# A change to a kernel

A Trainium2 kernel in Tile. Each change is traced through the code before it is run; then its result is given, and at the end why.

## The inputs

From the reference program:

~~~python
D_MODEL = 1024
BATCH = 1
SEQ = 512
DEPTH = 2
N_MIXERS = 2
N_HEADS = 16
HEAD_DIM = D_MODEL // N_HEADS
Q_BLOCK = 128
SSM_GROUP = 16
N_GROUPS = D_MODEL // SSM_GROUP
STATE = 64
D_FF = ((8 * D_MODEL // 3 + 127) // 128) * 128
CONV_W = 3
N_ATTN = (DEPTH + 1) // 2
N_SSM = DEPTH // 2
EPS = 1e-6
DT_MIN = 1e-3
DT_MAX = 1e-1
kernel_name = "hybrid_stickbreak_s5_convffn_adaln"
_drawn_inputs = setup_inputs
def setup_inputs(seed: int = 0) -> dict:
    key = jax.random.key(seed)
    ks = iter(jax.random.split(key, 40))
    nrm = lambda shape, std: jax.random.normal(next(ks), shape, jnp.float32) * std
    D, G, P, H, F = D_MODEL, N_GROUPS, STATE, SSM_GROUP, D_FF
    n_idx = jnp.arange(P, dtype=jnp.float32)
    inp = {}
    inp["x"] = nrm((BATCH, SEQ, D), 1.0)
    inp["c"] = nrm((BATCH, D), 1.0)
    inp["norm_mix"] = 1.0 + nrm((DEPTH, D), 0.02)
    inp["norm_ffn"] = 1.0 + nrm((DEPTH, D), 0.02)
    inp["w_mod"] = nrm((DEPTH, D, 6 * D), 0.5 * D ** -0.5)
    inp["b_mod"] = nrm((DEPTH, 6 * D), 0.02)
    inp["w_qkv"] = nrm((N_ATTN, D, 3 * D), D ** -0.5)
    inp["w_o_attn"] = nrm((N_ATTN, D, D), D ** -0.5)
    inp["w_in_ssm"] = nrm((N_SSM, D, D), D ** -0.5)
    inp["a_re"] = -0.5 + nrm((N_SSM, G, P), 0.01)
    inp["a_im"] = math.pi * n_idx + nrm((N_SSM, G, P), 0.01)
    inp["log_dt"] = jax.random.uniform(next(ks), (N_SSM, G), jnp.float32,
                                       math.log(DT_MIN), math.log(DT_MAX))
    inp["b_re"] = nrm((N_SSM, G, P, H), (2 * H) ** -0.5)
    inp["b_im"] = nrm((N_SSM, G, P, H), (2 * H) ** -0.5)
    inp["c_re"] = nrm((N_SSM, G, H, P), (2 * P) ** -0.5 * 4.0)
    inp["c_im"] = nrm((N_SSM, G, H, P), (2 * P) ** -0.5 * 4.0)
    inp["d_skip"] = nrm((N_SSM, D), 1.0)
    inp["w_glu"] = nrm((N_SSM, D, D), D ** -0.5)
    inp["b_glu"] = nrm((N_SSM, D), 0.02)
    inp["w_o_ssm"] = nrm((N_SSM, D, D), D ** -0.5)
    inp["w_up"] = nrm((DEPTH, D, 2 * F), D ** -0.5)
    inp["conv_w"] = nrm((DEPTH, CONV_W, 2 * F), CONV_W ** -0.5)
    inp["conv_b"] = nrm((DEPTH, 2 * F), 0.02)
    inp["w_down"] = nrm((DEPTH, F, D), F ** -0.5)
    inp["norm_out"] = 1.0 + nrm((D,), 0.02)
    inp["w_fin"] = nrm((D, 2 * D), 0.5 * D ** -0.5)
    inp["b_fin"] = nrm((2 * D,), 0.02)
    return inp
def setup_inputs(seed=0):
    import zlib
    import numpy as np
    out = dict(_drawn_inputs(seed))
    spreads = {}
    factors = {'norm_mix': 8.0,
     'norm_ffn': 7.087,
     'a_re': 64.0,
     'b_im': 2.688,
     'c_im': 2.677,
     'b_glu': 64.0,
     'conv_b': 7.45,
     'norm_out': 8.333,
     'b_re': 2.978,
     'c_re': 2.949,
     'b_fin': 2.902}
    for name, (base, spread) in spreads.items():
        noise = np.random.default_rng([zlib.crc32(name.encode()), seed]).standard_normal(out[name].shape)
        drawn = base * np.exp(spread * noise) if base else spread * noise
        out[name] = __import__('jax').numpy.asarray(drawn.astype(out[name].dtype))
    for name, factor in factors.items():
        out[name] = (out[name] * factor).astype(out[name].dtype)
    return out
~~~

## The kernel

This version passes the check below. Parts that the changes do not touch are left out, as marked.

~~~python
import math
from contextlib import ExitStack, contextmanager
import concourse.bass as bass
import concourse.tile as tile
from concourse import mybir
F32 = mybir.dt.float32
F32R = mybir.dt.float32r
BF16 = mybir.dt.bfloat16
I32 = mybir.dt.int32
AF = mybir.ActivationFunctionType
ALU = mybir.AluOpType
PSUM = bass.MemoryType.PSUM
DRAM = bass.MemoryType.DRAM
P = 128
T = 512
D = 1024
KD = D // P
F = 2816
NF = F // P
NH = 16
HD = 64
NG = 64
NPAIR = NG // 2
GROUPS = (8, 8, 6)
CH = 8
NC = T // CH
EPS = 1e-6
NW = 5
MIDK = 1
STATK = 0
HEADK = 6
HEADS = (1, 2)
HEADB = (3, 2)
HEADW = (4, 8, 11, 13)
UPRE = 12
NACC = 6
NIDLE = (7, 4, 4)
USTG = (6, 7)
BGU = 2
PACE = 12.0
NHOLD = 2
APIN = 7
FILL = (4, 7, 10, 14)
FILL0 = (8, 10, 12, 14)
FILL7 = (6, 9, 12, 15)
TST = (0, 2, 3)
FINK = 5
FINV = 1
FINA = 8
FINS = 8
FINT = 1
FINL = 1
FORD = (0, 1, 2, 3, 4, 5, 6, 7)
FINC = 512
NGLU = 5
NU = 4
NPRE = 3
KPRE = 5
NWT = 4
MIDN = 2
TAIL = 3
DUP = 's'
QK = 'kq'
BGA = 5
ZM = ((1, 0), (1, 1), (3, 0), (3, 1))
OMB = 9
TAUX = 7
_COLS = [("c0", KD), ("norm_mix", 2 * KD), ("norm_ffn", 2 * KD), ("b_mod", 96), ("norm_out", KD),
         ("b_fin", 16), ("b_glu", KD), ("conv_w", 2 * 3 * 2 * NF), ("conv_b", 2 * 2 * NF),
         ("d_skip", KD), ("log_dt", NPAIR), ("a_re", NPAIR), ("a_im", NPAIR)]
_OFF = {}
# ... lines 72 to 75 left out
NSMALL = _n
NMOD = _OFF["conv_w"]
OUT_SHAPE = (2, D * T // 2)
def trunk(tc, I, out, tap=lambda *a: None):
    with ExitStack() as ctx:
        _trunk(ctx, tc, I, out, tap)
def _trunk(ctx, tc, I, out, tap):
    nc = tc.nc
    V, S, G, PE, SP = nc.vector, nc.scalar, nc.gpsimd, nc.tensor, nc.sync
    def pool(name, bufs=1, **kw):
        return ctx.enter_context(tc.tile_pool(name=name, bufs=bufs, **kw))
# ... lines 87 to 91 left out
    mm = pool("mm", 6, space=PSUM)
    aux = pool("aux", 2, space=PSUM)
    dram = pool("dram", space=DRAM)
    def bank(p=None, name="ps"):
        p = p or mm
        return p.tile([P, 512], F32, tag="b", name=name)
    x = [xp.tile([P, T], F32, tag=f"x{k}", name=f"x{k}") for k in range(KD)]
    small = cp.tile([P, NSMALL], F32, tag="small", name="small")
    consts = cp.tile([P, 272], F32, tag="consts", name="consts")
    gctx = ExitStack()
    gvp = gctx.enter_context(tc.tile_pool(name="gemv", bufs=1, side="right"))
    cact = gvp.tile([P, D], F32, tag="cact", name="cact")
    crow = wp.tile([P, D], F32, tag="wraw", bufs=3, name="crow")[0:1, :]
# ... lines 105 to 107 left out
    ident = consts[:, 0:128]
    maskf = consts[:, 128:256]
    delta = consts[:, 256:272]
    ones = cp.tile([P, P], F32, tag="ones", name="ones")
    V.memset(ones, 1.0)
    epst = cp.tile([P, 1], F32, tag="epst", name="epst")
    V.memset(epst, EPS)
    maskb = cp.tile([P, T], BF16, tag="maskb", name="maskb")
    def sm(name, i=0, n=KD):
        o = _OFF[name] + i
        return small[:, o:o + n]
    pin = {"head": []}
    line = {}
    def follow(eng, fn):
        with tc.issue_after(line[eng].ins) if eng in line else ExitStack():
            line[eng] = fn()
        return line[eng]
    def load_w(src, n=D, name="w", own=None, lined=False):
        raw = wp.tile([P, D], F32, tag="wraw", bufs=3, name=name + "_r")
# ... lines 127 to 134 left out
        if own:
            wh, wl = (own.tile([P, D], F32R, tag=name + g, name=name + g) for g in ("_h", "_l"))
        else:
            wh = wp.tile([P, D], F32R, tag="wH", bufs=NW, name=name + "_h")
            wl = wp.tile([P, D], F32R, tag="wL", bufs=NW, name=name + "_l")
# ... lines 140 to 144 left out
    def mm3(ps, lhs, rhs, start, stop, pinned=False):
        (ah, al), (bh, bl) = lhs, rhs
        ins = PE.matmul(ps, ah, bh, start=start, stop=False)
        if pinned:
            tc.keep_in_program_order(ins)
        PE.matmul(ps, ah, bl, start=False, stop=False)
        PE.matmul(ps, al, bh, start=False, stop=stop)
    def head_w(srcs, nm):
        hx = ExitStack()
        own = hx.enter_context(tc.tile_pool(name=f"hw{nm}", bufs=1, side="right", reuse_waits="tile"))
        return hx, [load_w(src, name=f"{nm}{q}", own=own if q < 2 else None) for q, src in enumerate(srcs)]
    def wk(w, k):
        if isinstance(w[0], list):
            return tuple(half[k // 4][:, k % 4 * P:(k % 4 + 1) * P] for half in w)
        return w[0][:, k * P:(k + 1) * P], w[1][:, k * P:(k + 1) * P]
    raw = cp.tile([P, 112], F32, tag="modraw", name="modraw")
    mod = cp.tile([P, 112], F32, tag="mod", name="mod")
    G.memset(raw, 0.0)
    def gemv_step(col, pinned=True, w=None, load=True, lined=False):
        if w is None:
            w = gvp.tile([P, D], F32, tag="wg", bufs=2, name=f"wg{col}")
        if load:
            SP.dma_start(w, I["w_modT"][col * P:(col + 1) * P, :])
        mul = lambda: V.scalar_tensor_tensor(w, w, 1.0, cact, ALU.mult, ALU.mult, accum_out=raw[:, col:col + 1])
        ins = follow("V", mul) if lined else mul()
        if pinned and not lined:
            tc.keep_in_program_order(ins)
    def gemv_fin(col, n=KD):
        b = sm("b_mod", col, n) if col < 96 else sm("b_fin", col - 96, n)
        V.tensor_tensor(mod[:, col:col + n], raw[:, col:col + n], b, ALU.add)
    def mcol(l, v, j):
        return l * 48 + v * 8 + j
# ... lines 177 to 181 left out
    def bg(n, pinned=True, lined=False):
        while n > 0 and bgq:
            c, f = bgq.pop(0)
            if c is None:
                gemv_fin(f)
            else:
                gemv_step(c, pinned, lined=lined)
                n -= 1
        if bgq and bgq[0][0] is None:
            gemv_fin(bgq.pop(0)[1])
    def scale_of(name, l, base):
        a = cp.tile([P, KD], F32, tag=f"A{name}{l}", name=f"A{name}{l}")
        V.scalar_tensor_tensor(a, mod[:, base:base + KD], 1.0, sm(name, l * KD), ALU.add, ALU.mult)
        return a
    HALF = (slice(0, T // 2), slice(T // 2, T))
    FULL = slice(0, T)
    def new_acc():
        return np_.tile([P, T], F32, tag="acc", bufs=1, name="acc")
    def acc_sq(acc, k, cr=FULL):
        if k == 0:
            S.activation(acc[:, cr], x[0][:, cr], AF.Square)
        else:
            sq = np_.tile([P, T], F32, tag="sq", bufs=2, name="sq")
            S.activation(sq[:, cr], x[k][:, cr], AF.Square)
            V.tensor_tensor(acc[:, cr], acc[:, cr], sq[:, cr], ALU.add)
    def rstd_new(acc):
        return dict(acc=acc, ps=bank(aux, "stat"), dg=np_.tile([P, T], F32, tag="dg", bufs=1, name="dg"), bc={})
    def pe_pin(ins):
        tc.keep_in_program_order(ins)
    def sqrt_table():
        warm = np_.tile([P, 64], F32, tag="warm", bufs=1, name="warm")[:, 0:1]
        tc.keep_in_program_order(S.activation(warm, ones[:, 0:1], AF.Sqrt))
    def rstd_y(R, cr, pinned=False, more=(), between=lambda: None):
# ... lines 215 to 224 left out
        v, sd, y, t = (np_.tile([P, 4], F32, tag=g, bufs=2, name=g)[:, :t1 - t0] for g in ("nv", "nsd", "ny", "ntm"))
# ... lines 226 to 232 left out
    def rstd_stat(R, cr, pinned=False):
        t0, t1 = cr.start // P, cr.stop // P
        dg = R["dg"]
        y = rstd_y(R, cr, pinned)
        for i in range(t0, t1):
            ins = V.tensor_scalar(dg[:, i * P:(i + 1) * P], ident, y[:, i - t0:i - t0 + 1], None, ALU.mult)
        return ins
    def rstd_bc(R, cr, pl, pinned=False):
        bc = bank(pl, "rbc")
        ins = PE.matmul(bc[:, cr], ones, R["dg"][:, cr], start=True, stop=True)
        if pinned:
            pe_pin(ins)
        R["bc"][cr.start] = bc
    def new_h():
        hh = [hp_.tile([P, T], F32R, tag=f"hH{k}", name=f"hH{k}") for k in range(KD)]
        hl = [hp_.tile([P, T], F32R, tag=f"hL{k}", name=f"hL{k}") for k in range(KD)]
        return hh, hl
    def half_cols(ap, cr):
        return ap.rearrange("p (j c) -> p j c", j=CH)[:, :, cr.start // CH:cr.stop // CH]
    def norm_tile(h, k, bc, a, b, cr=FULL, pinned=False, first=None, mid=None):
        n = cr.stop - cr.start
        t = np_.tile([P, T], F32, tag="nt1", bufs=2, name="nt1")[:, :n]
        u = np_.tile([P, T], F32, tag="nt2", bufs=1, name="nt2")[:, :n]
# ... lines 256 to 288 left out
    def behind_head(pins=None):
        with ExitStack() as st:
            for ins in pin["head"][-1] if pins is None else pins:
                st.enter_context(tc.issue_after(ins.ins))
            yield
    def resid(mt, ps, gate, cr, acc2, perm, lined=False):
        xs, pv = x[mt][:, cr], ps[:, cr]
        if perm:
            xs = xs.rearrange("p (c j) -> p j c", j=CH)
            pv = half_cols(ps, cr)
        add = lambda: V.scalar_tensor_tensor(xs, pv, gate, xs, ALU.mult, ALU.add)
        follow("V", add) if lined else add()
        if acc2 is not None:
            acc_sq(acc2, mt, cr)
    def out_proj(wsrc, rhs, gcol, acc2, nm, tail=TAIL, perm=False, n=D, after=lambda: None, part=(), last=None, head=None, getw=None, step=lambda: None, early={}):
# ... lines 304 to 307 left out
        def cols(ap, cr):
            return half_cols(ap, cr) if perm and cr != FULL else ap[:, cr]
        def run(ps, w, cr, mid={}, k0=0, pinned=False):
            for k in range(k0, nk):
                if k in mid:
                    mid[k]()
                mm3(cols(ps, cr), wk(w, k), (cols(rhs[k][0], cr), cols(rhs[k][1], cr)), k == 0, k == nk - 1, k in mid or pinned)
        def gate(mt):
            return mod[:, gcol + mt:gcol + mt + 1]
# ... lines 317 to 338 left out
        R = rstd_new(acc2)
# ... lines 340 to 356 left out
    def up_src(l, i, s):
        r = (l * 2 * NF + 2 * i + s) * P
        return I["w_up"][r:r + P, :]
    def ffn(l, R, prep=None, last=None, hook=lambda: None):
# ... lines 361 to 364 left out
        with ExitStack() as fc:
            fp = fc.enter_context(tc.tile_pool(name=f"ffn{l}", bufs=1, reuse_waits="tile"))
# ... lines 367 to 373 left out
            def split_next(lined=True):
                if todo:
                    src, n, nm = todo.pop(0)
                    made.append(load_w(src, n=n, name=nm, lined=lined))
            def take():
                if not made:
                    split_next(False)
                return made.pop(0)
            def conv(i, s, ps):
                mt = s * NF + i
                ca = fp.tile([P, T], F32, tag=f"ca{s}", bufs=2, name=f"ca{s}")
                cw = _OFF["conv_w"] + l * 3 * 2 * NF + mt
                cb = _OFF["conv_b"] + l * 2 * NF + mt
                tapw = [small[:, cw + q * 2 * NF:cw + q * 2 * NF + 1] for q in range(3)]
                follow("S", lambda: S.activation(ca, ps, AF.Identity, bias=small[:, cb:cb + 1], scale=tapw[2]))
                for q in (1, 2):
                    follow("V", lambda: V.scalar_tensor_tensor(ca[:, q:], ps[:, :T - q], tapw[2 - q], ca[:, q:], ALU.mult, ALU.add))
                return ca
            def unit_out(i, j, pss, nxt=lambda: None):
# ... lines 393 to 396 left out
                m = fp.tile([P, T], F32, tag="gm", bufs=1, name="gm")
                follow("V", lambda: V.tensor_tensor(m, cg, cv, ALU.mult))
                nxt()
                gh = fp.tile([P, T], F32R, tag=f"gH{j}", name=f"gH{i}")
                gl = fp.tile([P, T], F32R, tag=f"gL{j}", name=f"gL{i}")
# ... lines 402 to 407 left out
            def pace(us):
                credit[0] += us
                while credit[0] >= PACE:
                    credit[0] -= PACE
                    step()
# ... lines 413 to 442 left out
                def after():
                    if l == 0 and gi < 2:
                        bg(1, lined=True)
                    pace(5.4)
# ... lines 447 to 458 left out
    def attention(acc, late):
        with ExitStack() as av_, ExitStack() as ac:
            vp = av_.enter_context(tc.tile_pool(name="attnv", bufs=1, reuse_waits="tile"))
            otile = lambda i, nm: vp.tile([P, T], F32, tag=f"o{i}", name=nm)
            wgs = vp.tile([P, 4, D], F32, tag="vn", name="wgs")
            def wload(v, k):
                c = mcol(0, v, k)
                pe_pin(SP.dma_start(wgs[:, (2 * k + 1 - v) % 4, :], I["w_modT"][c * P:(c + 1) * P, :]))
# ... lines 467 to 470 left out
            a = cp.tile([P, KD], F32, tag="Amix0", name="Amix0")
            def loads(k):
                for v in (1, 0):
                    wload(v, k)
                raw = wp.tile([P, D], F32, tag="wraw", bufs=3, name=f"wv{k}_r")
                pin["load"] = SP.dma_start(raw, I["w_v"][k * P:(k + 1) * P, :])
                pe_pin(pin["load"])
                return raw
            def high(k):
                w = [wp.tile([P, D], F32R, tag=f"w{g.upper()}", bufs=NW, name=f"wv{k}_{g}") for g in "hl"]
                pe_pin(S.activation(w[0], raws[k], AF.Copy))
                return w
            def gv(v, k):
                gemv_step(mcol(0, v, k), True, wgs[:, (2 * k + 1 - v) % 4, :], False)
                c = mcol(0, v, k)
                pe_pin(S.activation(mod[:, c:c + 1], raw[:, c:c + 1], AF.Identity, bias=sm("b_mod", c, 1)))
                if v:
                    gain(k)
            def gain(k):
                wn = sm("norm_mix", k, 1)
                pe_pin(S.activation(a[:, k:k + 1], mod[:, mcol(0, 1, k):mcol(0, 1, k) + 1], AF.Identity, bias=wn, scale=wn))
            def prods(k, w):
                for i in vo:
                    nb, tt = divmod(i, 4)
                    mm3(vb[i], (h[0][k][:, tt * P:(tt + 1) * P], h[1][k][:, tt * P:(tt + 1) * P]),
                        (w[0][:, nb * 512:(nb + 1) * 512], w[1][:, nb * 512:(nb + 1) * 512]), k == 0, k == KD - 1, k == 0)
            R = rstd_new(acc)
            R["bc"] = {0: bank(aux, "rbc"), T // 2: bank(name="rbc")}
            rb = np_.tile([P, T], F32, tag="sq", bufs=2, name="rb")
            gv(1, 0)
            spare = bank(name="spare")
            def idle(n):
                for q in range(n):
                    pe_pin(PE.matmul(spare[:, :P], ones, ones, start=True, stop=True))
# ... lines 505 to 512 left out
            raw0 = wp.tile([P, D], F32, tag="wraw", bufs=3, name="wv0_r")
            pe_pin(SP.dma_start(raw0, I["w_v"][0:P, :]))
            wv0 = [wp.tile([P, D], F32R, tag=f"w{g.upper()}", bufs=NW, name=f"wv0_{g}") for g in "hl"]
            def high0(q):
                cs = slice(q * 512, (q + 1) * 512)
                pe_pin(S.activation(wv0[0][:, cs], raw0[:, cs], AF.Copy))
            def low0(q):
                cs = slice(q * 512, (q + 1) * 512)
                if q == 0:
                    high0(1)
                pe_pin(V.tensor_tensor(wv0[1][:, cs], raw0[:, cs], wv0[0][:, cs].bitcast(F32), ALU.subtract))
            high0(0)
            gv(0, 0)
            h = new_h()
            vo = (0, 1, 4, 5, 2, 3, 6, 7)
            vb = [None] * 8
            for n, i in enumerate(vo):
                vb[i] = bank(mm if n < 6 else aux, f"v{i}")
            raws = {1: loads(1)}
            SP.dma_start(small[:, NMOD:], I["small"][:, NMOD:])
            raws[2] = loads(2)
            for q, cr in enumerate(HALF):
                norm_tile(h, 0, R["bc"][cr.start], a, mod[:, 0:KD], cr, pinned=True, mid=lambda: low0(q))
            for cr in HALF:
                pe_pin(S.activation(rb[:, cr], R["bc"][cr.start][:, cr], AF.Copy))
            prods(0, wv0)
            w = high(1)
            gv(1, 1)
            for k in range(1, KD):
                def mid():
                    nxt[0] = high(k + 1) if k < KD - 1 else None
                    pe_pin(V.tensor_tensor(w[1], raws[k], w[0].bitcast(F32), ALU.subtract))
                    if k < KD - 1:
                        gv(1, k + 1)
                nxt = [None]
                def first():
                    gv(0, k)
                    if k + 2 < KD:
                        raws[k + 2] = loads(k + 2)
                norm_tile(h, k, rb, a, mod[:, 0:KD], FULL, True, first, mid)
                prods(k, w)
                w = nxt[0]
            last_load = pin["load"]
            G.memset(maskb[:, :T - P], 0.0)
            G.tensor_scalar(maskb[:, T - P:], maskf, -1.0, 1.0, ALU.mult, ALU.add)
            vn = vp.tile([P, 4, D], F32, tag="vn", name="vn")
# ... lines 559 to 566 left out
            warm = np_.tile([P, 64], F32, tag="warm", bufs=1, name="warm")[:, 0:1]
            pe_pin(S.activation(warm, ones[:, 0:1], AF.Sigmoid))
            ap = ac.enter_context(tc.tile_pool(name="attn", bufs=1, reuse_waits="tile"))
            kz = [[ap.tile([P, T], F32R, tag=f"kz{b}{h2}", name=f"kz{b}{h2}") for h2 in range(2)] for b in range(2)]
            for b in range(2):
                for h2 in range(2):
                    G.memset(kz[b][h2][(1 - h2) * HD:(2 - h2) * HD].bitcast(F32), 0.0)
            with behind_head([last_load]):
                SP.dma_start(sV[0:1, :].rearrange("o (a b) -> (o a) b", a=16), kz[0][0][HD:HD + 16, :D // 16].bitcast(F32))
            vs = [otile(i, f"vs{i}") for i in range(8)]
            for i in range(8):
                nb, tt = divmod(i, 4)
                SP.dma_start(sV[1 + tt * P:1 + (tt + 1) * P, nb * 512:(nb + 1) * 512], vn[:, tt, nb * 512:(nb + 1) * 512])
            for i in range(8):
                nb, tt = divmod(i, 4)
                SP.dma_start(vs[i], sV[tt * P:(tt + 1) * P, nb * 512:(nb + 1) * 512])
            for i in range(8):
                nb, tt = divmod(i, 4)
                dst = vn[:, tt, nb * 512:(nb + 1) * 512]
                V.tensor_tensor(dst, dst, vs[i], ALU.subtract)
            scale = HD ** -0.5
            oT = [None] * 8
            qk = [None] * 8
            wts = [None] * 8
            def proj(pr):
                units, r = [], [None, None]
                qk[pr] = r
                def unit(s, w, ps, k):
                    mm3(ps, wk(w, k), (h[0][k], h[1][k]), k == 0, k == KD - 1)
                    if k < KD - 1:
                        return
                    lo, hi = slice(0, HD), slice(HD, P)
                    if s:
                        kl = kz[pr % 2]
                        st = [ap.tile([P, T], F32R, tag=g, bufs=2, name=f"{g}{pr}") for g in ("kA", "kB")]
                    else:
                        st = [np_.tile([P, T], F32, tag=g, bufs=2, name=f"q_{g}{pr}").bitcast(F32R) for g in ("sq", "nt1")]
                    for h2, (t, own, other) in enumerate(((st[0], lo, hi), (st[1], hi, lo))):
                        S.activation(t[own], ps[own], AF.Copy)
                        if s:
                            if DUP == "d":
                                SP.dma_start(t[other], t[own])
                            elif DUP == "s":
                                S.activation(t[other], ps[own], AF.Copy)
                            else:
                                (V if DUP == "v" else G).tensor_copy(t[other], t[own])
                            V.tensor_tensor(kl[h2][own], ps[own], t[own].bitcast(F32), ALU.subtract)
                        else:
                            V.tensor_tensor(t[other], ps[own], t[own].bitcast(F32), ALU.subtract)
                    r[s] = st + kl if s else st
                for nm in QK:
                    s = "qk".index(nm)
                    w = load_w(I["w_qk"][(2 * pr + s) * P:(2 * pr + s + 1) * P, :], name=f"w{nm}{pr}")
                    ps = bank(name=f"{nm}{pr}")
                    units += [lambda s=s, w=w, ps=ps, k=k: unit(s, w, ps, k) for k in range(KD)]
                return units
            def z_row(pr, i):
                qs, ks = qk[pr]
                if i == 0:
                    wts[pr] = [[None] * 4 for _ in range(2)]
                n = (i + 1) * P
                m = max(n, 2 * P)
                zs = []
                for h2 in range(2):
                    z = bank(mm if (i, h2) in ZM else aux, f"z{pr}_{i}_{h2}")
                    q = qs[h2][:, i * P:(i + 1) * P]
                    PE.matmul(z[:, :m], q, ks[h2][:, :m], start=True, stop=False)
                    PE.matmul(z[:, :m], q, ks[2 + h2][:, :m], start=False, stop=True)
                    zs.append(z)
                for h2 in range(2):
                    om = ap.tile([P, T], F32, tag="om", bufs=OMB, name="om")
                    S.activation(om[:, :n], zs[h2][:, :n], AF.Sigmoid, scale=-scale)
                    pin["scan"] = V.tensor_tensor_scan(om[:, :n][:, ::-1], om[:, :n][:, ::-1], maskb[:, T - n:][:, ::-1], 1.0, ALU.mult, ALU.max)
                    wts[pr][h2][i] = om
            wT = {}
            def t_grp(pr, gi):
                js = ((0,), (1,), (2, 3))[gi]
                for h2 in range(2):
                    pt = bank(aux if pr >= TAUX else mm, name=f"t{pr}_{h2}_{gi}")
                    c = 0
                    for j in js:
                        for i in range(j, 4):
                            ins = PE.transpose(pt[:, c:c + P], wts[pr][h2][i][:, j * P:(j + 1) * P], ident)
                            if pr >= APIN:
                                pe_pin(ins)
                            c += P
                    t = ap.tile([P, T], F32, tag="wT", bufs=NWT, name="wT")
                    S.activation(t[:, :c], pt[:, :c], AF.Identity, bias=ones[:, 0:1], scale=-1.0)
                    wT[pr, h2, gi] = t
            po = {}
            def av(pr, js):
                if 0 in js:
                    po[pr] = bank(name=f"o{pr}")
                for j in js:
                    for h2 in range(2):
                        src = wT[pr, h2, min(j, 2)]
                        src = src[:, 256:384] if j == 3 else src[:, :T - j * P]
                        hd = (2 * pr + h2) * HD
                        ins = PE.matmul(po[pr][h2 * HD:(h2 + 1) * HD, j * P:], vn[:, j, hd:hd + HD], src, start=j == 0, stop=j == 3)
                        if pr >= APIN:
                            pe_pin(ins)
                if 3 in js and pr >= 6:
                    S.activation(oh[pr], po[pr], AF.Copy)
                    V.tensor_tensor(ol[pr], po[pr], oh[pr].bitcast(F32), ALU.subtract)
                elif 3 in js:
                    o = otile(pr, f"oT{pr}")
                    S.activation(o, po[pr], AF.Copy)
                    tap(f"o{pr}", o)
                    oT[pr] = o
            def window(pr, units, fill=FILL, hooks={}):
                n, done = len(units), 0
                pv = pr - 1
                for st, share in enumerate(fill):
                    want = -(-n * share // 16)
                    for u in units[done:want]:
# ... lines 682 to 698 left out
            def wsrc(mt):
                return I["w_oa"][mt * P:(mt + 1) * P, :]
# ... lines 701 to 712 left out
            def wo_unit(mt, k):
                if not k:
                    part[mt][1] = bank(name=f"wo{mt}")
                if k not in have:
                    have.add(k)
                    S.activation(oh[k], oT[k], AF.Copy)
                    V.tensor_tensor(ol[k], oT[k], oh[k].bitcast(F32), ALU.subtract)
                mm3(part[mt][1], wk(part[mt][0], k), (oh[k], ol[k]), k == 0, False, APIN < 8)
            have = {6, 7}
            def wo_units(ks, mts):
                return [lambda mt=mt, k=k: wo_unit(mt, k) for k in ks for mt in mts]
            part.append([load_w(wsrc(2), name="wo2"), None])
            window(7, wo_units(range(KPRE), range(3)), FILL7)
            with behind_head([pin["scan"]]):
                bg(4, False)
            early = {mt: load_w(wsrc(mt), name=f"wo{mt}") for mt in (3, 4)}
            def half_w(mt, tags):
                early[mt] = load_w(wsrc(mt), name=f"wo{mt}", own=[otile(q, f"wo{mt}_{i}").bitcast(F32R) for i, q in enumerate(tags)])
            window(8, wo_units(range(KPRE, 7), range(3)), hooks={0: lambda: half_w(5, (6, 7, 0, 1)), 2: lambda: half_w(6, (2, 3, 4, 5))})
            ac.close()
            acc2 = new_acc()
            R = out_proj(wsrc, list(zip(oh, ol)), mcol(0, 2, 0), acc2, "wo", part=[(w, ps, 7) for w, ps in part], early=early,
                         head=([up_src(0, q, s) for q in range(2) for s in range(2)], "upo"))
        return R
    sB = dram.tile([8, P, 2, 512], F32, tag="sB", name="sB")
    sC = dram.tile([8, P, 8, P], F32, tag="sC", name="sC")
    sT = dram.tile([8, P, 8, P], F32, tag="sT", name="sT")
    sR = dram.tile([8, P, 2, 256], F32, tag="sR", name="sR")
    sL = dram.tile([2, 8, NPAIR * P], F32, tag="sL", name="sL")
    decay = cp.tile([P, NPAIR], F32, tag="decay", name="decay")
    def ssm_prep(fc):
        pp = fc.enter_context(tc.tile_pool(name="prep", bufs=1, reuse_waits="tile"))
        E = G
        def cmul(orr, oi, ar, ai, br, bi, t1, t2, e=E):
            e.tensor_tensor(t1, ar, br, ALU.mult)
            e.tensor_tensor(t2, ai, bi, ALU.mult)
            e.tensor_tensor(orr, t1, t2, ALU.subtract)
            e.tensor_tensor(t1, ar, bi, ALU.mult)
            e.tensor_tensor(t2, ai, br, ALU.mult)
            e.tensor_tensor(oi, t1, t2, ALU.add)
        def bcast(ap, n):
            return ap.rearrange("p (q o) -> p q o", o=1).to_broadcast([P, ap.shape[1], n])
        def gen():
            pw = pp.tile([P, 2, 9, NPAIR], F32, tag="pw", name="pw")
            npi = pp.tile([P, 9, NPAIR], F32, tag="npi", name="npi")
            fr, fi = (pp.tile([P, NPAIR], F32, tag=g, name=g) for g in ("fr", "fi"))
            tc1 = ExitStack()
            pt_ = tc1.enter_context(tc.tile_pool(name="prept", bufs=1, reuse_waits="tile"))
            def v32(tag, n=NPAIR, dt=F32):
                return pt_.tile([P, n], dt, tag=tag, name=tag)
            def expo(dst, src):
                xx, k, r, p = (v32(f"e{q}") for q in range(4))
                ki = v32("eki", dt=I32)
                MAGIC = 12582912.0
# ... lines 767 to 785 left out
            NA = 9
            an, k, co, si = (pt_.tile([P, NA, NPAIR], F32, tag=g, name=g) for g in ("an", "sk", "co", "si"))
            for q in range(NA):
                V.tensor_scalar(an[:, q, :], ph, float(1 << q), None, ALU.mult)
            MAGIC = 12582912.0
# ... lines 791 to 807 left out
            tmp, tmp2 = (pt_.tile([P, 3, NPAIR], F32, tag=g, name=g) for g in ("c1", "c2"))
# ... lines 809 to 828 left out
            lf = pt_.tile([P, 2, 8, NPAIR], F32, tag="lf", name="lf")
            lt1, lt2 = (pt_.tile([P, 8, NPAIR], F32, tag=g, name=g) for g in ("lt1", "lt2"))
# ... lines 831 to 833 left out
            def lf_out():
                pt = bank(aux, "ptl")
                for m in range(4):
                    pe_pin(PE.transpose(pt[:, m * P:(m + 1) * P], lf[:, m // 2, m % 2 * 4:m % 2 * 4 + 4, :].rearrange("p a q -> p (a q)"), ident))
                lt = pt_.tile([P, 4, P], F32, tag="lt", name="lt")
                S.activation(lt.rearrange("p m n -> p (m n)"), pt, AF.Copy)
                SP.dma_start(sL.rearrange("r (s a) (q n) -> (a q) (r s) n", s=2, n=P), lt)
            HP = NPAIR // 2
            for hb in range(2):
                ps_ = slice(hb * HP, (hb + 1) * HP)
                tb = pt_.tile([P, 2, HP, NC], F32, tag="tb", name="tb")
                tt = pt_.tile([P, 2, HP, 32], F32, tag="tt", name="tt")
# ... lines 846 to 859 left out
            pb = tc2.enter_context(tc.tile_pool(name="prepb", bufs=1, reuse_waits="tile"))
            kza = pb.tile([P, 2, 112 + P], F32, tag="kz", name="kz")
            bda = pb.tile([P, 2, 2, 4, 32], F32, tag="bd", name="bd")
            E.memset(kza[:, :, :112], 0.0)
            E.memset(bda, 0.0)
            t1 = pb.tile([P, 4 * 144], F32, tag="t1", name="t1")
            t2 = pb.tile([P, 4 * 144], F32, tag="t2", name="t2")
            bb = pb.tile([P, 2, NPAIR, 16], F32, tag="bb", name="bb")
            ball = pb.tile([P, 2, NPAIR, 16], F32, tag="bl", name="ball")
            for ri in range(2):
                SP.dma_start(ball[:, ri].rearrange("p a b -> p (a b)"), I[("b_re", "b_im")[ri]])
            def v3(t):
                return t[:, :512].rearrange("p (q o) -> p q o", o=16)
            cmul(bb[:, 0], bb[:, 1], ball[:, 0], ball[:, 1], bcast(fr, 16), bcast(fi, 16), v3(t1), v3(t2))
            def direct(bi, bd, cl):
                pk = bank(aux, f"pk{bi}")
                for ri in range(2):
                    for q in range(4):
                        pe_pin(PE.matmul(pk[q * 32:(q + 1) * 32, :P], bd[:, ri, q, :], cl[:, ri, q, 0:8, :].rearrange("p a h -> p (a h)"), start=ri == 0, stop=ri == 1))
                kz = kza[:, bi % 2, :]
                S.activation(kz[:, 112:], pk[:, :P], AF.Copy)
                V.scalar_tensor_tensor(kz[:, 112:128], delta, sm("d_skip", bi, 1), kz[:, 112:128], ALU.mult, ALU.add)
                for j in range(8):
                    SP.dma_start(sT[bi].rearrange("(h j) g c -> j g h c", j=8)[j], kz[:, 112 - 16 * j:240 - 16 * j])
            def held(out, in_):
                tc.keep_in_program_order(SP.dma_start(out, in_))
            def load_bl(bi):
                lam = pb.tile([P, 2, 512], F32, tag="lam", name="lam")
                bt = pb.tile([P, 2, 512], F32, tag="bt", name="bt")
                cs = slice(bi * 512, (bi + 1) * 512)
                for ri in range(2):
                    held(lam[:, ri, :], sL[ri, :, cs].rearrange("(o j) x -> o j x", o=1).to_broadcast([16, 8, 512]))
                    held(bt[:, ri, :], I[("b_reT", "b_imT")[ri]][:, cs].rearrange("h (o x) -> h o x", o=1).to_broadcast([16, 8, 512]))
                return lam, bt
            def cl_out(bi, cl):
                for ri in range(2):
                    for g2 in range(2):
                        held(sC[bi, ri * 64:ri * 64 + 64].rearrange("n (q g) c -> g n q c", g=2)[g2],
                             cl[g2 * 64:g2 * 64 + 64, ri, :, 1:, :].rearrange("n q a h -> n q (a h)"))
            owe = None
            nxt = load_bl(0)
            for bi in range(8):
# ... lines 902 to 904 left out
                bc = pb.tile([P, 2, 4, 16], F32, tag="bc", name="bc")
                for ri in range(2):
                    held(bc[:, ri].rearrange("p a b -> p (a b)"), I[("c_re", "c_im")[ri]][:, bi * 64:(bi + 1) * 64])
                bl = pb.tile([P, 2, 512], F32, tag="bl", name="bl")
# ... lines 909 to 916 left out
                cl = pb.tile([P, 2, 4, 9, 16], F32, tag="cl", name="cl")
                def v4(t):
                    return t[:, :4 * 144].rearrange("p (q a h) -> p q a h", q=4, a=9)
                def cpv(ap):
                    v = ap[:, :, qs].rearrange("p a q -> p q a")
                    return v.rearrange("p q (a o) -> p q a o", o=1).to_broadcast([P, 4, 9, 16])
                def cv(ri):
                    return bc[:, ri].rearrange("p q (o h) -> p q o h", o=1).to_broadcast([P, 4, 9, 16])
# ... lines 925 to 940 left out
        def step():
            try:
                with behind_head(), behind_head(pin["prep"]):
                    next(g)
                return True
            except StopIteration:
                return False
        return step
    sU = dram.tile([8, CH, P, NC], F32, tag="sU", name="sU")
    sV = dram.tile([T + 1, D], F32, tag="sV", name="sV")
    def ssm(R):
# ... lines 952 to 954 left out
        with ExitStack() as zc:
            zp = zc.enter_context(tc.tile_pool(name="ssz", bufs=1, reuse_waits="tile"))
            zf = [zp.tile([P, T], F32, tag=f"z{k}", name=f"z{k}") for k in range(KD)]
            blk = [dict() for _ in range(8)]
            with ExitStack() as sc:
                tp = sc.enter_context(tc.tile_pool(name="sst", bufs=1, reuse_waits="tile"))
                def load_scan(bi):
                    d = blk[bi]
                    d["B"] = tp.tile([P, 2, 512], F32, tag="pB", bufs=2, name="pB")
                    d["R"] = tp.tile([P, 2, 256], F32, tag="pR", bufs=2, name="pR")
                    for g, src in (("B", sB), ("R", sR)):
                        follow("P", lambda: SP.dma_start(d[g].rearrange("p r n -> p (r n)"), src[bi].rearrange("p r n -> p (r n)")))
                def load_out(bi):
                    d = blk[bi]
                    d["T"] = tp.tile([P, 8, P], F32, tag="pT", bufs=2, name="pT")
                    d["C"] = tp.tile([P, 8, P], F32, tag="pC", bufs=2, name="pC")
                    for g, src in (("T", sT), ("C", sC)):
                        follow("P", lambda: SP.dma_start(d[g].rearrange("p r n -> p (r n)"), src[bi].rearrange("p r n -> p (r n)")))
                for bi in range(2):
                    load_scan(bi)
                for bi in range(2):
                    load_out(bi)
                hx, ws = pin["hw"]
                hd = [(ws[bi], bank(name=f"u{bi}")) for bi in range(4)]
                head_mm(R, h, a, b, hd)
                hx.close()
                sp = sc.enter_context(tc.tile_pool(name="ssm", bufs=1, reuse_waits="tile"))
                dense = []
                def run(n):
                    for q in range(min(n, len(dense))):
                        dense.pop(0)()
                def mm(*q, **kw):
                    pe_pin(PE.matmul(*q, **kw))
                def u_out(bi, ps):
                    d = blk[bi]
                    ut = sp.tile([P, CH, NC], F32, tag="ut", bufs=2, name="ut")
                    S.activation(ut, ps.rearrange("p (c j) -> p j c", j=CH), AF.Copy)
                    S.dma_start(sU[bi].rearrange("j p c -> p j c"), ut)
                    u = d["u"] = sp.tile([P, 8, NC], F32, tag="u", bufs=NU, name="u")
                    pin["u"] = SP.dma_start(u.rearrange("p g c -> p (g c)"), sU[bi].rearrange("j (h g) c -> h j (g c)", g=8))
                for bi in range(4):
                    u_out(bi, hd[bi][1])
                u_loads = pin["u"]
                bg(2)
                rhos = [sp.tile([P, 4, NC], F32, tag=f"rho{q}", name=f"rho{q}") for q in range(2)]
                sts = [sp.tile([P, 8, NC], F32, tag=f"st{q}", name=f"st{q}") for q in range(2)]
# ... lines 1001 to 1003 left out
                def st_scan(bi):
# ... lines 1005 to 1007 left out
                    S.activation(rho[:, :, 1:], decay[:, bi * 4:bi * 4 + 4].rearrange("p (q o) -> p q o", o=1).to_broadcast([P, 4, NC - 1]), AF.Copy)
                    pv = bank(aux, name=f"pv{bi}")
                    for q in range(4):
                        for ri in range(2):
                            for g2 in range(2):
                                mm(pv[g2 * 64:g2 * 64 + 64, ri * 256 + q * 64:ri * 256 + q * 64 + 64],
                                   d["B"][:, ri, q * P + g2 * 64:q * P + g2 * 64 + 64], u[:, 2 * q + g2, :], start=True, stop=True)
                    R = d["R"]
# ... lines 1016 to 1018 left out
                    def tmp(tag, bufs=1):
                        return sp.tile([P, 2, 256], F32, tag=tag, bufs=bufs, name=tag)
# ... lines 1021 to 1029 left out
                    for ri in range(2):
                        pin["comb"] = V.tensor_tensor(s1[:, ri], s1[:, ri], s2[:, ri], (ALU.subtract, ALU.add)[ri])
                    st = d["st"] = sts[bi % 2]
                    for ri in range(2):
# ... lines 1034 to 1036 left out
                def st_out(bi):
                    d = blk[bi]
                    u, st = d["u"], d["st"]
                    py = bank(aux, name=f"py{bi}")
                    for src, tab in ((u, "T"), (st, "C")):
                        for q in range(4):
                            for g2 in range(2):
                                mm(py[g2 * 64:g2 * 64 + 64, q * P:(q + 1) * P], src[:, 2 * q + g2, :], d[tab][:, 2 * q + g2, :],
                                   start=tab == "T" and q == 0, stop=tab == "C" and q == 3)
                    yn = d["yn"] = sp.tile([P, 8, 4, 16], F32, tag="yn", bufs=2, name="yn")
                    S.activation(yn.rearrange("p i q h -> p q i h"), py.rearrange("p (q i h) -> p q i h", q=4, i=8), AF.Copy)
                def st_tr(bi):
                    yn = blk[bi]["yn"]
                    for i in range(4):
                        pe_pin(PE.transpose(pz[:, i * P:(i + 1) * P], yn[:, 2 * i:2 * i + 2].rearrange("p i q h -> p (i q h)"), ident))
                    for i in range(2):
                        for g2 in range(2):
                            S.activation(zf[bi][g2 * 64:g2 * 64 + 64].rearrange("p (a i c) -> p a i c", a=4, i=2)[:, :, i, :],
                                         pz[i * 64:i * 64 + 64].rearrange("p (a g c) -> p a g c", a=4, g=2)[:, :, g2, :], AF.Gelu_apprx_tanh)
                    tap(f"z{bi}", zf[bi])
                def u_units(bi):
                    with behind_head(pin["head"][HEADW[bi - 4]]):
                        w = load_w(I["w_in"][bi * P:(bi + 1) * P, :], name=f"win{bi}")
                    ps = bank(name=f"u{bi}")
                    def unit(k):
                        mm3(ps, wk(w, k), (h[0][k], h[1][k]), k == 0, k == KD - 1, True)
                        if k == KD - 1:
                            u_out(bi, ps)
                    dense.extend(lambda k=k: unit(k) for k in range(KD))
                def glu_units(k):
                    with behind_head([u_loads]):
                        w = load_w(I["w_gluk"][k * P:(k + 1) * P, :], n=NGLU * P, name=f"wglk{k}")
                    S.activation(zh[0][k], zf[k], AF.Copy)
                    V.tensor_tensor(zh[1][k], zf[k], zh[0][k].bitcast(F32), ALU.subtract)
                    dense.extend(lambda mt=mt: mm3(gb[mt], wk(w, mt), (zh[0][k], zh[1][k]), k == 0, k == KD - 1, True) for mt in range(NGLU))
                def glu_w(mt):
                    return load_w(I["w_glu"][(mt - NGLU) * P:(mt - NGLU + 1) * P, :], name=f"wgl{mt}")
# ... lines 1074 to 1082 left out
                run(USTG[1])
                pz = bank(name="pz")
                gb = None
                for s_ in range(2, 10):
# ... lines 1087 to 1093 left out
                    if s_ > 2:
                        if s_ == 3:
                            zh = new_h()
                            gb = [bank(name=f"glu{mt}") for mt in range(NGLU)]
                        glu_units(s_ - 3)
                    run(2)
                    st_tr(s_ - 2)
                    if s_ >= 8:
                        with behind_head([pin["comb"]]):
                            bg(4, False)
                    run(100)
                gw, g5 = glu_w(NGLU), bank(aux, name=f"glu{NGLU}")
                for k in range(KD - 1):
                    mm3(g5, wk(gw, k), (zh[0][k], zh[1][k]), k == 0, False, True)
# ... lines 1108 to 1111 left out
            gp = zc.enter_context(tc.tile_pool(name="ssg", bufs=1, reuse_waits="tile"))
            gz = []
            for mt in range(KD):
                if mt < len(gb):
                    ps = gb[mt]
                else:
                    w = glu_w(mt)
                    ps = bank(name=f"glu{mt}")
                    for k in range(KD):
                        mm3(ps, wk(w, k), (zh[0][k], zh[1][k]), k == 0, k == KD - 1)
                sg = gp.tile([P, T], F32, tag="sg", bufs=2, name="sgl")
                S.activation(sg, ps, AF.Sigmoid, bias=sm("b_glu", mt, 1))
                V.tensor_tensor(sg, sg, zf[mt], ALU.mult)
                gh = gp.tile([P, T], F32R, tag=f"gzH{mt}", name=f"gzH{mt}")
                gl = gp.tile([P, T], F32R, tag=f"gzL{mt}", name=f"gzL{mt}")
# ... lines 1127 to 1132 left out
            R = out_proj(lambda mt: I["w_os"][mt * P:(mt + 1) * P, :], gz, mcol(1, 2, 0), acc2, "wos", perm=True, after=lambda: bg(min(1, sum(q[0] is not None for q in bgq) - 24)),
# ... lines 1134 to 1142 left out
    for k in range(KD):
        sq = acc if k == 0 else np_.tile([P, T], F32, tag=("sq", "nt1")[k % 2], bufs=2, name="sq")
# ... lines 1145 to 1153 left out
    R = attention(acc, late)
    for k in range(KD):
        tap(f"x1_{k}", x[k])
    R = ffn(0, R, prep=ssm_prep)
    for k in range(KD):
        tap(f"x2_{k}", x[k])
    R = ssm(R)
# ... lines 1161 to 1163 left out
    H = T // 2
    out_t = out[0].rearrange("(d t) -> d t", t=H)
    out_n = out[1].rearrange("(t d) -> t d", d=D)
    with ExitStack() as fctx:
        F_ = {}
        def hook():
            bg(1000)
            gctx.close()
            op = F_["op"] = fctx.enter_context(tc.tile_pool(name="fin", bufs=1, side="right", reuse_waits="tile"))
            F_["a"] = scale_of("norm_out", 0, mcol(2, 1, 0))
            sF = dram.tile([D], F32, tag="sF", name="sF")
            SP.dma_start(sF.rearrange("(k p) -> p k", p=P), b)
            F_["brow"] = op.tile([P, D], F32, tag="brow", name="brow")
            SP.dma_start(F_["brow"], sF.rearrange("(o d) -> o d", o=1).to_broadcast([P, D]))
        ca, cb = HALF
        def last(R):
            op, a, brow = F_["op"], F_["a"], F_["brow"]
            bcs = op.tile([P, H], F32, tag="bcs", name="bcs")
            bci = S.activation(bcs, R["bc"][0][:, ca], AF.Copy)
            sq = op.tile([P, T], F32, tag="sq", name="sq7")
            sqi = V.tensor_tensor(sq[:, cb], x[KD - 1][:, cb], x[KD - 1][:, cb], ALU.mult)
            xa = [op.tile([P, H], F32, tag=f"xa{k}", name=f"xa{k}") for k in range(KD)]
# ... lines 1186 to 1189 left out
            def tr(ks):
                for k in ks:
                    for tt in range(2):
                        pe_pin(PE.transpose(pt[2 * tt + k // 4][:, (k % 4) * P:(k % 4 + 1) * P], xa[k][:, tt * P:(tt + 1) * P], ident))
            y = rstd_y(R, cb, True, [sq], lambda: tr(range(FINK)))
            tr(range(FINK, KD))
            o2 = [op.tile([P, 2, H], F32, tag=f"o2{q}", name="fo") for q in range(4)]
            for q, k in enumerate(FORD):
                t = op.tile([P, H], F32, tag="t", bufs=4, name="ft")
# ... lines 1199 to 1210 left out
            for q in [(1, n - 1)] + [(tt, c) for tt in range(2) for c in range(n) if (tt, c) != (1, n - 1)]:
# ... lines 1212 to 1214 left out
                o = op.tile([P, FINC], F32, tag="on", bufs=2 * n, name="fn")
# ... lines 1216 to 1224 left out
    def pack(w):
        k, m = w.shape
        return w.reshape(k // P, P, m // P, P).transpose(2, 1, 0, 3).reshape(m, k)
    def vec(v):
        return v.reshape(-1, P).T
    def pairs(v):
        return v.reshape(NPAIR, 2 * 64).T
    def pairs16(v):
        return v.reshape(NPAIR, P, 16).transpose(1, 0, 2).reshape(P, NPAIR * 16)
# ... lines 1234 to 1282 left out
def _assemble(o):
    import numpy as np
    return np.concatenate([o[0].reshape(D, T // 2).T, o[1].reshape(T // 2, D)], axis=0).reshape(1, T, D)
def kernel(**inputs):
    import concourse.bacc as bacc
    from concourse.bass_utils import run_bass_kernel_spmd
    arrays = {f"in_{k}_dram": v for k, v in _layout(inputs).items()}
    nc = bacc.Bacc("TRN2", target_bir_lowering=False, num_devices=1)
    aps = {k: nc.dram_tensor(f"in_{k}_dram", arrays[f"in_{k}_dram"].shape, F32, kind="ExternalInput").ap()
           for k in (n[3:-5] for n in arrays)}
    out = nc.dram_tensor("out_0_dram", OUT_SHAPE, F32, kind="ExternalOutput").ap()
    with tile.TileContext(nc, schedule_with_timeline_sim=True) as tc:
        trunk(tc, aps, out)
    r = run_bass_kernel_spmd(nc, [arrays], core_ids=[0])
    return _assemble(r.results[0]["out_0_dram"])
~~~

## The check

Each version is built for the chip and then run in the instruction-level simulator with its race detector on. The run must end, and the outputs must be finite and agree with the reference within bounds. A version can fail by a data race, a semaphore race, a deadlock, NaN or inf, wrong values, a read of memory that it has not written, or a refusal by the build. The simulator fills memory that was never written with NaN and refuses most reads of bytes that still belong to an earlier tile. Tile gives a tile its slot at its first write; tiles of one tag take their slots in the order in which the code first writes them, while other ready work may be reordered; a deadlock over slots is found when the kernel is built. The race detector takes semaphore waits and drains, with what follows from them, as order. Queue order serves between TensorE's matmuls and transposes, except in the row-tile case below; on another engine it does not order a compute instruction's write after an earlier compute instruction's read, whatever the distance. It also counts as data races, when nothing orders them, two engines on one PSUM bank and 32-partition quadrant, reads included; two matmuls from different row tiles of one tiling mode into one bank and quadrant; and two Pool instructions in which different Q7 cores both read or both write the same 16 partitions, the cores being counted from each operand's start partition. A wait on an engine's compute instruction covers its earlier compute instructions. Most reads of SBUF or PSUM bytes last written under another tensor's name are refused, padding included.

## Change 1, to the kernel above

~~~diff
--- before.py
+++ after.py
@@ -641,17 +641,18 @@
             wT = {}
             def t_grp(pr, gi):
                 js = ((0,), (1,), (2, 3))[gi]
+                pts = [bank(aux if pr >= TAUX else mm, name=f"t{pr}_{h2}_{gi}") for h2 in range(2)]
+                blocks = [(j, i) for j in js for i in range(j, 4)]
+                for turn in range(2):
+                    for n, (j, i) in enumerate(blocks):
+                        for h2 in range(2):
+                            r = HD * (turn ^ h2)
+                            ins = PE.transpose(pts[h2][:, n * P + r:n * P + r + HD], wts[pr][h2][i][r:r + HD, j * P:(j + 1) * P], ident[r:r + HD, r:r + HD])
+                            pe_pin(ins)
+                c = len(blocks) * P
                 for h2 in range(2):
-                    pt = bank(aux if pr >= TAUX else mm, name=f"t{pr}_{h2}_{gi}")
-                    c = 0
-                    for j in js:
-                        for i in range(j, 4):
-                            ins = PE.transpose(pt[:, c:c + P], wts[pr][h2][i][:, j * P:(j + 1) * P], ident)
-                            if pr >= APIN:
-                                pe_pin(ins)
-                            c += P
                     t = ap.tile([P, T], F32, tag="wT", bufs=NWT, name="wT")
-                    S.activation(t[:, :c], pt[:, :c], AF.Identity, bias=ones[:, 0:1], scale=-1.0)
+                    S.activation(t[:, :c], pts[h2][:, :c], AF.Identity, bias=ones[:, 0:1], scale=-1.0)
                     wT[pr, h2, gi] = t
             po = {}
             def av(pr, js):
~~~

### Trace

1. The diff has one hunk, in `t_grp`.
- Both PSUM tiles `pts[0]` and `pts[1]` are now named up front (tag "b", pool `aux` if `pr >= TAUX`, else `mm`, [128, 512] fp32, one bank each).
- `blocks` lists the (j, i) pairs.
- Each 128x128 transpose becomes two: input `wts[pr][h2][i][r:r + HD, j*P:(j+1)*P]` ([64, 128]), identity `ident[r:r + HD, r:r + HD]` ([64, 64]), output `pts[h2][:, n*P + r:n*P + r + HD]` ([128, 64]), with `r = HD * (turn ^ h2)`.
- Every transpose is pinned with `pe_pin`; before, only those with `pr >= APIN`.
- `c = len(blocks) * P`; the activations into `wT` follow all the transposes.

2. Blocks and columns.
- gi=0: js=(0,), blocks (0,0),(0,1),(0,2),(0,3), c=512.
- gi=1: blocks (1,1),(1,2),(1,3), c=384.
- gi=2: blocks (2,2),(2,3),(3,3), c=384.
The old loop walked j then i in the same order with `c += P`, so block n still starts at column n*128. `av` reads `src[:, 256:384]` for j=3, which is block n=2, (3,3). For j=2 it reads `src[:, :256]`, blocks (2,2),(2,3). The layout agrees.

3. Are the values the same? The old output is out[a, n*128 + b] = om[b, j*128 + a]. The new one gives out[a, n*128 + r + b'] = om[r + b', j*128 + a] for b' in 0..63. The slice `ident[r:r+64, r:r+64]` of an identity is a 64x64 identity. For h2=0, turn 0 has r=0 and turn 1 has r=64. For h2=1, turn 0 has r=64 and turn 1 has r=0. Both halves of every block get written, so `pts[h2][:, :c]` is fully covered before the activation reads it.

4. Are the input bytes written? `z_row` writes `om[:, :n]` with n=(i+1)*128 on all 128 partitions. Blocks have j <= i, so column (j+1)*128 <= n. The last block of gi=2 reads columns 384:512 of `wts[pr][h2][3]`, where n=512. In range.

5. Are the operands legal? Input and identity both start at SBUF partition r, 0 or 64, and the output starts at PSUM partition 0 with 128 partitions. The Trainium skill, "TensorE: Matmul & The Clock Gate", states that the row of the tile position must match the start partition of both operands and the column must match the output's start, at 0/32/64/96. Rows 0 and 64 with column 0 meet that. The output is fp32, 64 columns, at byte offsets (n*128 + r)*4, at most 448*4 = 1792 and ending at 2048, inside the bank.

6. Written-bits. Each transpose writes columns no other transpose of that tile writes. With the first-matmul flag it clears the bank's bits and overwrites, leaving the data of earlier halves in place. No accumulation group lives in these tiles, so nothing depends on the cleared bits.

7. Row tiles per bank. The transposes contract over 64 partitions, so r=0 runs in row tile 0 and r=64 in row tile 64, in one tiling mode. Pinned order for gi=0, written as bank, row tile, columns:
- turn 0, n=0: pts[0] row 0, 0:64; pts[1] row 64, 64:128.
- turn 0, n=1: pts[0] row 0, 128:192; pts[1] row 64, 192:256.
- turn 0, n=3: pts[0] row 0, 384:448; pts[1] row 64, 448:512.
- turn 1, n=0: pts[0] row 64, 64:128; pts[1] row 0, 0:64.
- turn 1, n=3: pts[0] row 64, 448:512; pts[1] row 0, 384:448.
Within one turn each bank sees a single row tile, and the two row tiles go to two live tiles, which are different banks. Across turns, bank `pts[0]` gets row tile 0 and then row tile 64, and `pts[1]` the reverse. All write partitions 0 to 127, so all four quadrants are shared.

8. Does anything order turn 1 after turn 0 in one bank? The Trainium skill, "PSUM — Partial Sum Buffer", states that different row tiles cannot access one bank at the same time, that software must synchronise them, and that such a pair raised a collision or gave wrong sums. The check accepts queue order between TensorE's matmuls and transposes except across row tiles of one tiling mode in one bank and quadrant. The candidates for order:
- `pe_pin` is `tc.keep_in_program_order(ins)`. It fixes issue order and is not a wait or drain.
- Tile gives two TensorE writes into one tile queue order only, and the column ranges are disjoint, so there is no data dependency either.
- Input waits: turn 1 reads `wts[pr][h2][i]` partitions written by the same scan instruction that turn 0 already waited for, and the same `ident`. No new wait arises from them.
- The activation reading `pts[h2]` waits on both turns but comes after them.
- Unpinned work such as the `window` units or `z_row` matmuls may land between the turns. A wait such an instruction carries would order the pair only if it follows from completion of a turn 0 transpose, or a later TensorE instruction. `window` is partly left out, so the interleaving is not traced.
In the printed code, the pairs turn 0 n=3 and turn 1 n=0 are at most three instructions apart: pts[1] row 64, pts[0] row 64, pts[1] row 0. No line puts a semaphore wait there. The code has 8 pairs times 3 groups of `t_grp` calls, two banks each, so a chance wait would have to fall at the turn boundary every time.

9. Slots. Both banks are now open together from the second transpose. For `pr < 7` this takes two of the 6 `mm` slots, shared with the projection banks, `po` and the `z` banks in `ZM`. For pr=7 it takes both `aux` slots, also used by the `z` banks outside `ZM`. A `z` bank is released by its sigmoid, which needs an `om` slot out of OMB=9. `om` tiles are now held until turn 1. If a sigmoid waited for an `om` slot freed only by turn 1 while `pts[1]` waited for that `z` bank, the build would find a cycle. One pair holds 8 `om` tiles, and which rows of the next pair are open depends on `window`, which is left out. The printed lines do not show such a cycle, so it remains a possibility only.

10. `wT` tiles. They are written in the same order, h2=0 then h2=1, with NWT=4. SBUF use is unchanged, and the one activation per bank is ordered by Tile after all transposes into it.

11. Weighing. Values, coverage, bounds and operand rules hold (steps 2 to 6). A slot deadlock at build (step 9) would come earlier but rests on unprinted lines. The fault of steps 7 and 8 follows from the printed lines: `r = HD * (turn ^ h2)` sends row tiles 0 and 64 into the same bank and quadrants with only queue order between the turns. The forecast is that the race detector reports it at the first `t_grp` call, at the start of turn 1, as a data race on a PSUM bank.

Verdict before the run: it fails with a data race (chance of passing: 10 in 100).

### Result

The version failed with a data race.

~~~text
PsumBankConflict: PSUM bank conflict (core 0): PE WRITE(t0_0_0_881) and the earlier PE WRITE(t0_0_0_881) both use PSUM bank 3, partitions 0-31, and nothing orders them: the earlier instruction is PE instruction #354 and engine PE is only synchronized with PE instructions through #329. PSUM collision: two Tensor Engine matmuls from different row tiles (stationary operands at SBUF partitions 0 and 64, tiling mode 64x128) write the same PSUM bank quadrant (partitions 0-127 and 0-127) without ordering. The PE array runs different row tiles of one tiling mode concurrently; on trn2 this is NRT error 1004 (PSUM_COLLISION) at 4 or more fp32 columns per matmul and silently wrong sums at 1-2 columns.
Prior Instruction I-889 :  PE Matmult wait:S[DVE_49]>=94 out=[dt.float32@t0_0_0_881_set+384:[[512, 128], [1, 64]]] in=[dt.float32@consts_87_set:[[272, 64], [1, 64]], dt.float32@om_822_set:[[512, 64], [1, 128]]] start_tensor_calc=True stop_tensor_calc=True is_transpose=True tile_size=(64, 128) tile_position=(0, 0) 
Current Instruction I-891 :  PE Matmult out=[dt.float32@t0_0_0_881_set+64:[[512, 128], [1, 64]]] in=[dt.float32@consts_87_set+17472:[[272, 64], [1, 64]], dt.float32@om_768_set+32768:[[512, 64], [1, 128]]] start_tensor_calc=True stop_tensor_calc=True is_transpose=True tile_size=(64, 128) tile_position=(64, 0) 
~~~

## Trying a fix

Step 8 found this fault: "PE WRITE(t0_0_0_881)" is `pts[0]`. I-889 is turn 0, block 3 (offset 384, position (0, 0)); I-891 is turn 1, block 0 (offset 64, position (64, 0)). PE is synchronized only through #329, before #354. Each bank needs one row tile.

~~~diff
--- before.py
+++ after.py
@@ -648,10 +648,15 @@
                         for h2 in range(2):
                             r = HD * (turn ^ h2)
-                            ins = PE.transpose(pts[h2][:, n * P + r:n * P + r + HD], wts[pr][h2][i][r:r + HD, j * P:(j + 1) * P], ident[r:r + HD, r:r + HD])
+                            o = h2 * (T // 2) + n * HD
+                            ins = PE.transpose(pts[turn ^ h2][:, o:o + HD], wts[pr][h2][i][r:r + HD, j * P:(j + 1) * P], ident[r:r + HD, r:r + HD])
                             pe_pin(ins)
                 c = len(blocks) * P
                 for h2 in range(2):
                     t = ap.tile([P, T], F32, tag="wT", bufs=NWT, name="wT")
-                    S.activation(t[:, :c], pts[h2][:, :c], AF.Identity, bias=ones[:, 0:1], scale=-1.0)
+                    for g in range(2):
+                        o = h2 * (T // 2)
+                        S.activation(t[:, :c].rearrange("p (n b) -> p n b", b=P)[:, :, g * HD:(g + 1) * HD],
+                                     pts[g][:, o:o + c // 2].rearrange("p (n b) -> p n b", b=HD),
+                                     AF.Identity, bias=ones[:, 0:1], scale=-1.0)
                     wT[pr, h2, gi] = t
             po = {}
~~~

Bank 0 now takes only row tile 0 and bank 1 only row tile 64, while neighbouring transposes still alternate. Two heads times four blocks times 64 columns fill exactly 512. Two strided activations per head interleave the halves, covering every column of `t[:, :c]`. Each bank is now held until both heads are copied, so its release also depends on both `wT` slots; a slot cycle through the left-out `window` lines is the main risk, judged small because the failing version built. Chance of passing: 84 in 100.

The patched version passed the check.

The run confirms that one row tile per bank removes the race, with values in bounds; the patched version was not run on a chip. The patch cures the fault and adds no wait between turns. It gives up the layout of one bank and one copy for each head: each head now needs two strided copies, and each bank is held until both heads are copied. "Each bank needs one row tile" is too strong, since a wait between the turns would also order the writes.

## Why change 1 failed

The rule stands in the message and in the Trainium skill, "PSUM — Partial Sum Buffer": different row tiles must not write one bank and quadrant at once, and software must synchronize them. Before the change, every write into `pt` used all 128 rows from partition 0, so queue order served.

A chip would be harmed where the two overlap: the skill measured error 1004 at 4 or more fp32 columns, and these write 64. Not run on a chip.

The trace in hindsight. The forecast was right. Steps 7 and 8 decided it, and both hold: step 7 lists the two reported writes, and step 8 placed the race at that turn boundary. The doubt in step 8 about a chance wait from the left-out `window` is settled for the first call: the second write carries none, and the message has PE synchronized with its own instructions only through #329, before #354. The slot cycle of step 9 did not arise, since the failing version was built and run, and the patched version, which still opens both banks together, passed. The failing version never reached a comparison of values; the patched version keeps the 64-row transposes of step 3 and its values agree, though its PSUM column layout differs from that of step 2.

To carry over. When a transpose or matmul is split over row tiles, such as 64-row halves, list for each PSUM bank every row tile that writes it over the whole loop, not only within one turn. A bank and quadrant that changes row tile within one tiling mode needs a wait or a drain between the writes; `pe_pin` and disjoint columns give none. Choosing the bank by row tile avoids the change.
